# A change to a kernel

A Trainium2 kernel in raw Bass. Each change is traced through the code before it is run; then its result is given, and at the end why.

## The inputs

From the reference program:

~~~python
D_MODEL = 1024
BATCH = 1
SEQ = 1024
DEPTH = 1
N_MIXERS = 4
GROUP_W = D_MODEL // N_MIXERS
D_MIX = N_MIXERS * GROUP_W
NORM_EPS = 1e-6
POOL_WINDOWS = (2, 4, 8, 16)
POOL_CG = GROUP_W // 4
HEAD_DIM = 64
ATT_HEADS = GROUP_W // HEAD_DIM
ATT_KV_HEADS = 2
ATT_WINDOW = 128
ATT_BLOCK = 128
CONV_W = 3
RWKV_HEAD = 64
RWKV_HEADS = GROUP_W // RWKV_HEAD
LORA_W = 32
LORA_A = 32
LORA_V = 32
LORA_G = 64
RWKV_GN_EPS = 64e-5
N_A = GROUP_W
N_B = (ATT_HEADS + 2 * ATT_KV_HEADS) * HEAD_DIM
N_C = 3 * GROUP_W
N_D = 3 * GROUP_W + LORA_W + LORA_A + LORA_G
N_IN = N_A + N_B + N_C + N_D
N_GROUPS = 4
EXP_PER_GROUP = 8
N_EXPERTS = N_GROUPS * EXP_PER_GROUP
TOP_K_IN_GROUP = 2
D_EXPERT = 128
kernel_name = 'hybrid_parallel_heads_hmoe'
~~~

The reference program's inputs, by name, type and shape:

~~~text
x: float32 [1, 1024, 1024]
c: float32 [1, 1024]
w_ada: float32 [1, 1024, 6144]
b_ada: float32 [1, 6144]
norm1_g: float32 [1, 1024]
norm2_g: float32 [1, 1024]
w_in: float32 [1, 1024, 2432]
w_out: float32 [1, 1024, 1024]
pool_w: float32 [1, 4, 64, 64]
pool_scale: float32 [1, 256]
attn_sinks: float32 [1, 4]
conv_w: float32 [1, 3, 256]
rwkv_mu: float32 [1, 896]
rwkv_w0: float32 [1, 256]
rwkv_w2: float32 [1, 32, 256]
rwkv_a0: float32 [1, 256]
rwkv_a2: float32 [1, 32, 256]
rwkv_g2: float32 [1, 64, 256]
rwkv_k_k: float32 [1, 256]
rwkv_k_a: float32 [1, 256]
rwkv_r_k: float32 [1, 256]
rwkv_ln_g: float32 [1, 256]
rwkv_ln_b: float32 [1, 256]
rwkv_v0: float32 [0, 256]
rwkv_v1: float32 [0, 256, 32]
rwkv_v2: float32 [0, 32, 256]
moe_w_grp: float32 [1, 1024, 4]
moe_b_grp: float32 [1, 4]
moe_w_exp: float32 [1, 1024, 32]
moe_b_exp: float32 [1, 32]
moe_w_gate: float32 [1, 32, 1024, 128]
moe_w_up: float32 [1, 32, 1024, 128]
moe_w_down: float32 [1, 32, 128, 1024]
final_g: float32 [1024]
~~~

## The kernel

This version passes the check below. Parts that the changes do not touch are left out, as marked.

~~~python
# ... lines 1 to 4 stand in the diff
F32 = mybir.dt.float32
I32 = mybir.dt.int32
U32 = mybir.dt.uint32
ALU = mybir.AluOpType
ACT = mybir.ActivationFunctionType
AX = mybir.AxisListType
ds = bass.ds
P = 128
D = 1024
T = 1024
KD = D // P
NT = T // P
HD = 64
CH = 64
PAD = 16
TW = T + PAD
EPS = 1e-6
# ... lines 22 to 34 left out
ORDER = [B_Q, B_Q + 1, B_KEY, B_VAL, B_POOL, B_POOL + 1, *range(B_BG, NB), *range(B_R, B_POOL)]
# ... lines 36 to 38 left out
COL_POOL, COL_ATT, COL_CONV, COL_RWKV = 0, 256, 768, 1536
ZB = 7
R_ADA, R_G1, R_G2, R_MU, R_W0, R_A0, R_KK, R_KA, R_RK, R_LNG, R_LNB, R_PS, R_CW, NR = \
# ... lines 42 to 47 stand in the diff
    return (3, 5, 7, 8)[m]
class Chain:
    def __init__(self, eng, sem):
        self.eng, self.sem, self.base, self.n, self.loop = eng, sem, 0, 0, None
    def at(self):
        return self.base + self.n if self.loop is None else self.loop[0] * self.loop[1] + (self.base + self.n)
# ... lines 54 to 56 left out
    def wait(self):
        self.eng.wait_ge(self.sem, self.at())
    def step(self, ins):
        self.note(ins)
        self.wait()
    def enter(self, reg, per):
        self.base, self.n, self.loop = self.base + self.n, 0, (reg, per)
# ... lines 64 to 66 left out
        self.base, self.n, self.loop = self.base + per * turns, 0, None
def build(nc, w, out):
    ctx = ExitStack()
    with ctx:
        def sb(name, shape, dt=F32):
            return ctx.enter_context(nc.sbuf_tensor(name, shape, dt))
        def sem(name):
            return ctx.enter_context(nc.semaphore(name))
        PS = [ctx.enter_context(nc.psum_tensor(f"bank{i}", [P, 512], F32)) for i in range(8)]
        xn2_d = nc.dram_tensor("xn2_d", [T, D], F32, kind="Internal")
        y_d = nc.dram_tensor("y_d", [2 * T, D], F32, kind="Internal")
        REG_P = sb("REG_P", [P, NB * TW])
        REG_W = sb("REG_W", [P, 15360])
        REG_Y = sb("REG_Y", [P, 8192])
# ... lines 81 to 88 left out
        hT, o = area(REG_W, 0, KD, T)
        A_ATT = o
        xsq, o = area(REG_W, o, 2, D)
        xin, _ = area(REG_Y, 0, NT, D)
        A_WIN = 15360 - 2 * KD * P
        win, _ = area(REG_W, A_WIN, 2, KD, P)
        ada, _ = area(REG_P, 0, 4, KD, 512)
# ... lines 96 to 107 left out
        acc, o = area(REG_P, 4 * KD * 512, 4, 512)
# ... lines 109 to 154 left out
        x1, o = area(REG_P, 0, NT, D)
        xn2, o = area(REG_P, o, 2, D)
# ... lines 157 to 163 left out
        for reg, at in places:
# ... lines 165 to 174 left out
        fg, o = area(REG_Y, o, D)
# ... lines 176 to 198 left out
        yab = [area(REG_W, j * 2 * D, 2, D)[0] for j in range(NT - 1)] + [area(REG_P, NT * D, 2, D)[0]]
        ident = sb("ident", [P, P])
        bones = sb("bones", [P, P])
        tri = sb("tri", [P, P])
        ones = sb("ones", [P, P])
# ... lines 204 to 213 left out
        mhalf = sb("mhalf", [P, 8])
        prow = sb("prow", [NR, P])
        pc = sb("pc", [P, NR])
# ... lines 217 to 221 left out
        cc = sb("cc", [P, KD])
        ct = sb("ct", [P, KD])
        mod = sb("mod", [P, 48])
        s1 = sb("s1", [P, KD])
        s2 = sb("s2", [P, KD])
        hp = sb("hp", [P, 8])
        brk = sb("brk", [P, 2, P])
        gtb = sb("gtb", [P, 2, D])
        diag = sb("diag", [P, 2, P])
        b0 = sb("b0", [P, 2])
        ss = sb("ss", [P, 2])
        rs = sb("rs", [P, 2])
        mx = sb("mx", [P, 4])
        nm = sb("nm", [P, 4])
        es = sb("es", [P, 4])
        sm = sb("sm", [P, 4])
        rd = sb("rd", [P, 4])
        nrm = sb("nrm", [P, 8])
# ... lines 240 to 253 left out
        def mskb():
            return msk[:, :, :].rearrange("p a t -> p (a t)").unsqueeze(1).to_broadcast([P, 4, 2 * CH])
        def identb(n):
            return identq[:, :].unsqueeze(1).to_broadcast([P, n, CH])
        v = {n: w[n] for n in w}
        xd = v["x"].rearrange("b t d -> (b t) d")
# ... lines 260 to 266 stand in the diff
                 "w_go w_tanh w_lora w_th w_tha w_sg w_gg w_L w_exp w_sq w_ss w_nrm w_nrp w_nrt w_nrT w_nrb w_nbu "
                 "w_ops w_tok w_tka w_abp w_ab w_akp w_ak w_bl w_x1 w_xp w_xa w_xta w_t1p w_t1 w_x2p w_x2t w_w1p w_w1 w_uzp w_uz "
                 "w_rgp w_G w_re w_pre w_hp w_S w_yp w_y w_mean w_yc w_bonp w_bon w_yT "
                 "wo_ld xr_ld op_ps op_x1 op_xn op_tp op_ta op_td op_lg op_lgd "
# ... lines 271 to 273 left out
                 "rt_c rt_e1 rt_e2 rt_oh f_go ov_go f_x2 f_o").split()
        s = {n: sem(n) for n in names}
        s_ada = [sem(f"ld_ada{i}") for i in range(4)]
# ... lines 277 to 284 left out
        ada_v = v["w_ada"].rearrange("l (p k) n -> (l p) k n", k=KD)
# ... lines 286 to 291 left out
        def _(sp):
            def row(n, r, k):
                return sp.dma_start(prow[r:r + k, :], v[n])
            sp.dma_start(cc[:, :], v["c"].rearrange("b (p k) -> (b p) k", k=KD)).then_inc(s["ld_c"], 16)
            def load_ada(b):
                sp.dma_start(ada[:, b], ada_v[:, :, b * 512:(b + 1) * 512]).then_inc(s_ada[b], 16)
# ... lines 298 to 314 stand in the diff
                    for n in range(2):
                        c0 = COL_ATT + (b - B_Q + 2 * n) * HD
# ... lines 317 to 331 left out
            sp.wait_ge(s["const_ready"], 1)
# ... lines 333 to 338 left out
            sp.dma_start(sink[:, :], v["attn_sinks"].to_broadcast([P, 4])).then_inc(s["ld_misc"], 16)
            sp.dma_start(rbias[:, 0:GROUPS], v["moe_b_grp"].to_broadcast([P, GROUPS])).then_inc(s["ld_misc"], 16)
            sp.dma_start(rbias[:, GROUPS:], v["moe_b_exp"].to_broadcast([P, E])).then_inc(s["ld_misc"], 16)
            sp.dma_start(wr[:, :, 0:GROUPS], v["moe_w_grp"].rearrange("l (k p) n -> (l p) k n", p=P)).then_inc(s["ld_misc"], 16)
            sp.dma_start(wr[:, :, GROUPS:], v["moe_w_exp"].rearrange("l (k p) n -> (l p) k n", p=P)).then_inc(s["ld_misc"], 16)
            for i in range(2):
                sp.dma_start(gtb[:, i], v["b_ada"][:, (2 + 3 * i) * D:(3 + 3 * i) * D].to_broadcast([P, D])).then_inc(s["ld_misc"], 16)
            sp.wait_ge(s["acc_ready"], 4)
            for i in range(2, NB):
                sp.wait_ge(s["proj_ps"], i - 1)
                load_win(i)
                for h in range(2 * (i - 4), 2 * (i - 4) + 2) if 4 <= i < 12 else ():
                    if h >= 2:
                        sp.wait_ge(s["acb_ready"], h - 1)
                    sp.dma_start(adb[:, h % 2], ada_v[:, :, 2048 + h * 256:2304 + h * 256]).then_inc(s_ada[h % 2], 16)
# ... lines 354 to 357 left out
            for j in range(NT):
                sp.dma_start(x1[:, j], xd[j * P:(j + 1) * P, :]).then_inc(s["xr_ld"], 16)
            def load_expert(u, e, done):
                for dst, src in ((wg, wg_v), (wu, wu_v), (wd, wd_v)):
                    if isinstance(e, int):
                        sp.dma_start(dst[u], src[:, e]).then_inc(done, 16)
                    else:
                        sp.dma_start(dst[u].unsqueeze(1), src[:, ds(e, 1)]).then_inc(done, 16)
            for e in range(5):
                load_expert(e, e, s_w[e])
            for j in range(NT):
                sp.wait_ge(s["op_xn"], j + 1)
                sp.dma_start(xn2_d[j * P:(j + 1) * P, :], xn2[:, j % 2]).then_inc(s_st[j % 2], 16)
# ... lines 371 to 373 left out
            sp.dma_start(fg, v["final_g"].rearrange("(o n) -> o n", o=1).to_broadcast([P, D])).then_inc(s["xr_ld"], 16)
# ... lines 375 to 388 left out
            for j in range(NT):
                for n in range(2):
                    sp.dma_start(yab[j][:, n], y_d[n * T + j * P:n * T + (j + 1) * P, :]).then_inc(s_w[j], 16)
            for j in range(NT):
                sp.wait_ge(s["f_o"], j + 1)
                sp.dma_start(outd[j * P:(j + 1) * P, :], yab[j][:, 0]).then_inc(s_fo, 16)
            sp.wait_ge(s_fo, 16 * NT)
        @block.gpsimd
        def _(gp):
            ch = Chain(gp, s["chain_pool"])
            def keep(o_, in_, pattern, base, cm, op=ALU.is_ge, fill=0.0):
                ch.step(gp.affine_select(out=o_, in_=in_, compare_op=op, fill=fill, base=base, pattern=pattern,
                                         channel_multiplier=cm))
            ch.note(gp.memset(ident[:, :], 0.0))
            ch.note(gp.memset(pw[:, :, :], 0.0))
            ch.note(gp.memset(bones[:, :], 0.0))
            ch.step(gp.memset(ones[:, :], 1.0))
            keep(ident[:, :], ident[:, :], [[-1, P]], 0, 1, ALU.not_equal, 1.0)
            ch.note(gp.memset(bones[0:64, 0:64], 1.0))
            ch.step(gp.memset(bones[64:P, 64:P], 1.0))
            gp.memset(mhalf[:, :], -0.5).then_inc(s["const_ready"], 1)
            gp.wait_ge(s["const_ready"], 1)
# ... lines 411 to 420 stand in the diff
            ch.step(gp.memset(lmf, 0.0))
            for l in range(6):
# ... lines 423 to 427 left out
            for c in range(2):
# ... lines 429 to 431 left out
                ch.step(gp.tensor_copy(identq[rr, :], ident[rr, rr]))
            ch.step(gp.iota(disti, pattern=[[1, 2 * P]], base=-P, channel_multiplier=-1))
# ... lines 434 to 450 left out
            gp.wait_ge(s["sh_ps"], 1)
# ... lines 452 to 458 left out
            for c in range(2):
                u = pT[:, B_POOL + c]
                src, dst, steps = u, pm1, 2 + 2 * c
                for n in range(steps):
# ... lines 463 to 470 left out
                    src, dst = dst, (pm2 if dst is pm1 else pm1)
# ... lines 472 to 487 left out
            def turn(m):
                for l in range(1, 6):
# ... lines 490 to 493 left out
                    gp.tensor_tensor(bl[:, l % 2], ab[:, :, 0, :], lmask[:, l:l + 1, :].to_broadcast([P, 8, CH]), ALU.mult)\
# ... lines 495 to 499 left out
            norm_power(front_norm(0))
            for m in range(TURNS):
# ... lines 502 to 508 stand in the diff
            gp.wait_ge(s_st[0], 16 * NT // 2)
            gp.wait_ge(s_st[1], 16 * NT // 2)
# ... lines 511 to 515 left out
            def pause():
                ch.note(gp.tensor_tensor(junk[:, :], mhalf[:, 0:1], mhalf[:, 0:1], ALU.mult))
# ... lines 518 to 563 left out
                gp.wait_ge(s["ov_sc"], i * 16 + 16)
                gather_overflow(i + (E + 1))
                gp.sem_inc(s["ov_go"], 1)
# ... lines 567 to 573 stand in the diff
                return pe.matmul(o_, l, r, start=start, stop=stop, skip_group_check=True)
            def columns(out_, sums, n):
                for q in range(n):
                    last = mm(out_[:, q:q + 1], sums[:, q * P:(q + 1) * P], ones[:, 0:1])
                return last
# ... lines 579 to 609 stand in the diff
            def shift_columns():
                for b in range(2):
                    pe.wait_ge(s["acc_ready"], b + 3)
                    last = columns(PS[7][:, 4 * b:4 * b + 4], acc[:, b], 4)
                last.then_inc(s["sh_ps"], 1)
            def shifted_out(i):
                pe.wait_ge(s["sh_ready"], 1)
                for k in range(KD):
                    last = mm(PS[6 - i][:, 0:1], win[:, i, k, :], mod[:, M_SH1 + k:M_SH1 + k + 1], k == 0, k == KD - 1)
                last.then_inc(s["proj_ps"], 1)
            def second_block():
                pe.wait_ge(s_win[1], 32)
                for k in range(KD):
# ... lines 623 to 626 left out
                    for h in range(2):
                        last = mm(PS[2 + h][:, :], win[:, 1, k, :], hT[:, k, h * 512:(h + 1) * 512], k == 0, k == KD - 1)
                    last.then_inc(s["proj_k"], 1)
                shifted_out(1)
            def project(par, loads, done, mid=None, shifted=False):
                pe.wait_ge(s_win[par], loads)
                if done is not None:
                    pe.wait_ge(s["proj_act"], done)
                    pe.wait_ge(s["proj_dve"], done)
                for k in range(KD):
# ... lines 637 to 643 stand in the diff
            def scores(nb):
                first = isinstance(nb, int) and nb == 0
                k0 = 1 if first else 0
                ks = slice(nb * P + (PAD - P * (1 - k0)), nb * P + PAD + P) if isinstance(nb, int) else \
# ... lines 648 to 652 left out
                for h in range(4):
                    last = mm(PS[4 + h // 2][:, (h % 2) * 256 + k0 * P:(h % 2) * 256 + 256], qz[:, h, :], pT[:, B_KEY, ks])
# ... lines 655 to 660 left out
            def flip_probs(nb, par, nxt=True):
                k0 = 1 if isinstance(nb, int) and nb == 0 else 0
# ... lines 663 to 670 left out
            def outputs(nb, par):
                k0 = 1 if isinstance(nb, int) and nb == 0 else 0
# ... lines 673 to 700 left out
            def beside(g, u, gates):
# ... lines 702 to 786 left out
            def pairs(left, m, done):
                for n in range(2):
                    for hh in range(2):
                        at = (n * 2 + hh) * P
# ... lines 791 to 801 left out
            def turn(m):
# ... lines 803 to 867 left out
                for n in range(2):
                    for hh in range(2):
                        at = (n * 2 + hh) * HD
# ... lines 871 to 879 left out
                for n in range(2):
                    for hh in range(2):
                        at = (n * 2 + hh) * HD
# ... lines 883 to 892 left out
                for c in range(2):
                    wait("w_G", 2, c + 1)
                    wait("w_re", 2, c + 1)
                    for n in range(2):
                        for h in range(4):
                            i, at = n * 4 + h, (n * 2 + h // 2) * HD
# ... lines 899 to 905 left out
                for n in range(2):
                    for c in range(2):
# ... lines 908 to 910 left out
                        for h in range(4):
                            at = (n * 2 + h // 2) * HD
                            last = mm(PS[2 + c][hb(h), at:at + HD], G[hb(h), n, c, h // 2, :], S[hb(h), i % 5, h // 2, :], False, True)
                        last.then_inc(s["w_hp"], 1)
                        for h in range(4):
                            at = (n * 2 + h // 2) * HD
# ... lines 917 to 943 left out
            for j in range(NT):
                if j + 1 < NT:
                    out_main(j + 1)
                pe.wait_ge(s["op_xn"], j + 1)
# ... lines 948 to 964 left out
            mm(PS[7][:, 256:256 + NT * E], ones[:, :], flat).then_inc(s["rt_pos"], 1)
# ... lines 966 to 1011 left out
        def _(act):
            def fn(o_, i_, f=ACT.Copy, **kw):
                return act.activation(o_, i_, f, **kw)
            act.wait_ge(s["ld_c"], 16)
            fn(ct[:, :], cc[:, :], ACT.Tanh, scale=0.5).then_inc(s["silu_t"], 1)
            def square(j):
# ... lines 1018 to 1040 stand in the diff
                    pT[:, ds(blk, 1), PAD:PAD + 512].rearrange("p o t -> p (o t)")
                if blk is None and i in MIXED:
                    b = ORDER[i]
                    fn(dst, PS[2 * par][:, :], scale=om[:, b:b + 1]).then_inc(s["proj_act"], 1)
                else:
                    fn(dst, PS[2 * par][:, :]).then_inc(s["proj_act"], 1)
            def queries(nb):
                first = isinstance(nb, int) and nb == 0
                k0 = 1 if first else 0
                tok = slice(nb * P + PAD, nb * P + PAD + P) if isinstance(nb, int) else ds(nb * P + PAD, P)
                at = slice(nb * P + PAD - P * (1 - k0), nb * P + PAD + P) if isinstance(nb, int) else ds(nb * P + (PAD - P), 2 * P)
# ... lines 1052 to 1057 left out
                fn(vs[:, k0 * P:], pT[:, B_VAL, at]).then_inc(s["att_q"], 1)
            def values(nb, par):
                k0 = 1 if isinstance(nb, int) and nb == 0 else 0
                act.wait_ge(s["att_vps"], nb + 1)
                fn(vt[:, par, k0:, :], PS[6][:, k0 * P:256].rearrange("p (a b) -> p a b", b=P)).then_inc(s["att_v"], 1)
            def exps(nb, par):
                k0 = 1 if isinstance(nb, int) and nb == 0 else 0
# ... lines 1065 to 1067 left out
                fn(es[:, :], es[:, :], ACT.Exp).then_inc(s["att_p"], 1)
            def flipped(nb):
                k0 = 1 if isinstance(nb, int) and nb == 0 else 0
# ... lines 1071 to 1074 left out
            for i in range(2):
                act.wait_ge(s["b0_ready"], i + 1)
                fn(pT[:, ORDER[i], PAD:PAD + 512], PS[2 * i][:, :], ACT.Identity, bias=b0[:, i:i + 1]).then_inc(s["proj_act"], 1)
# ... lines 1078 to 1099 left out
            for i in range(4):
                c, h = i // 2, i % 2
                act.wait_ge(s["pool_ps"], c + 1)
                fn(yT[:, c, h * 512:(h + 1) * 512], PS[6 + h][:, :], scale=pc[:, R_PS + c:R_PS + c + 1]).then_inc(s["pool_y"], 1)
# ... lines 1104 to 1107 left out
            def squash(m):
# ... lines 1109 to 1115 left out
                fn(lt[64:128, :], z6[64:128, :], ACT.Tanh, scale=0.5).then_inc(s["w_tanh"], 1)
                for p in range(2):
                    last = fn(sq[:, p], pT[:, B_K + p, PAD + m * W2:PAD + (m + 1) * W2], ACT.Square,
                              scale=pc[:, R_KK + p:R_KK + p + 1])
                last.then_inc(s["w_sq"], 1)
            def rates(m):
                for i, (dst, done) in enumerate(((lw, "w_th"), (aa, "w_tha"))):
                    act.wait_ge(s["w_lora"], 3 * m + i + 1)
                    for p in range(2):
                        last = fn(dst[:, p], PS[6 + i][:, p * W2:(p + 1) * W2], ACT.Tanh, scale=0.5,
                                  bias=hp[:, 2 * i + p:2 * i + p + 1])
                    last.then_inc(s[done], 1)
            def out_gate(m):
                act.wait_ge(s["w_lora"], 3 * m + 3)
                fn(gg[:, m % 3].rearrange("p a t -> p (a t)"), PS[7][:, :]).then_inc(s["w_gg"], 1)
            def decays(m):
# ... lines 1132 to 1134 left out
                fn(iP, Lc, ACT.Exp, scale=-1.0).then_inc(s["w_exp"], 1)
            def squares(m):
                act.wait_ge(s["w_yc"], m + 1)
                fn(sqt, yb, ACT.Square).then_inc(s["w_sq"], 1)
            def turn(m):
# ... lines 1140 to 1142 left out
                for i, (dst, bank) in enumerate(((bt, 2), (kt, 3), (vt_, 2))):
                    wait("w_tok", 4, i + 1)
                    fn(dst.rearrange("p n d -> p (n d)"), PS[bank][:, :]).then_inc(s["w_tka"], 1)
                wait("w_tok", 4, 4)
                fn(wk[:, :, 1, :], PS[3][:, :].rearrange("p (i d) -> p i d", d=HD)).then_inc(s["w_tka"], 1)
                for n in range(2):
                    wait("w_xp", 2, n + 1)
                    fn(xx[:, 4 * n:4 * n + 4, :], PS[2 + n][:, 0:256].rearrange("p (h t) -> p h t", h=4)).then_inc(s["w_xa"], 1)
# ... lines 1151 to 1153 left out
                fn(wk[:, :, 0, :], PS[6][:, :].rearrange("p (i d) -> p i d", d=HD)).then_inc(s["w_w1"], 1)
# ... lines 1155 to 1169 left out
                for n in range(2):
                    wait("w_uzp", 2, n + 1)
                    fn(uz[:, 4 * n:4 * n + 4].rearrange("p h a d -> p (h a d)"), PS[n][:, :], scale=-1.0).then_inc(s["w_uz"], 1)
                if more:
                    decays(m + 1)
                for i in range(4):
                    n, c = i // 2, i % 2
                    wait("w_hp", 4, i + 1)
                    for p in range(2):
                        at = (n * 2 + p) * HD
                        last = fn(S[:, (4 * m + i + 1) % 5, p, :], PS[2 + c][:, at:at + HD], scale=pend[:, m % 2, p, i:i + 1])
                    last.then_inc(s["w_S"], 1)
                    if n == 1:
                        wait("w_yp", 2, c + 1)
                        fn(yb.rearrange("p q (n c t) -> p n q c t", n=2, c=2)[:, :, :, c, :],
# ... lines 1185 to 1192 left out
            def modulated(dst, j, count, tr, done, bank=4):
                act.wait_ge(s[tr], count)
                for k in range(4):
                    last = fn(dst[:, k, :], PS[bank][:, k * P:(k + 1) * P], ACT.Identity, scale=s2[:, k:k + 1],
                              bias=mod[:, M_SH2 + k:M_SH2 + k + 1])
# ... lines 1198 to 1204 stand in the diff
            act.wait_ge(s["rt_e1"], 2)
            fn(small["e2"], small["e2"], ACT.Exp).then_inc(s["rt_e2"], 1)
            act.wait_ge(s["rt_n"], 1)
# ... lines 1208 to 1212 left out
            def hidden(e, par, pre="m_", free=True):
# ... lines 1214 to 1216 left out
                fn(th[:, par, :], PS[2 + par][:, 0:P], ACT.Tanh, scale=0.5).then_inc(s[pre + "th"], 1)
# ... lines 1218 to 1223 left out
            n_ov = act.value_load(idy[0:1, 0:1], min_val=1, max_val=OVT)
            with act.Fori(0, n_ov) as i:
                modulated(xt[:, 0], 0, i + (E + 1), "m_tx", "m_xa", 0)
                hidden(i + E, 0, free=False)
            for j in range(NT):
# ... lines 1229 to 1235 stand in the diff
            tt, ts, stt = dve.tensor_tensor, dve.tensor_scalar, dve.scalar_tensor_tensor
            def flat3(ap):
                return ap.rearrange("p a t -> p (a t)")
            dve.wait_ge(s["ld_c"], 16)
# ... lines 1240 to 1277 stand in the diff
            ch.note(ts(hp[:, 0:4], pc[:, R_W0:R_W0 + 4], 0.5, None, ALU.mult))
            ch.note(ts(hp[:, 4:6], pc[:, R_KA:R_KA + 2], 0.5, None, ALU.mult))
            ch.note(ts(hp[:, 6:8], pc[:, R_KA:R_KA + 2], -0.5, 1.0, ALU.mult, ALU.add))
# ... lines 1281 to 1302 stand in the diff
            dve.wait_ge(s["sh_ps"], 1)
            tt(mod[:, 0:8], PS[7][:, 0:8], pc[:, 0:8], ALU.add).then_inc(s["sh_ready"], 1)
# ... lines 1305 to 1311 stand in the diff
            dve.wait_ge(s["sel_ready"], 1)
            dve.reciprocal(rc16[:, :, :], rc16[:, :, :]).then_inc(s["rt_c"], 1)
            def projected(i, par, blk=None):
                dve.wait_ge(s["proj_ps"], i + 1)
                dst = pT[:, ORDER[i], PAD + 512:PAD + 1024] if blk is None else \
                    pT[:, ds(blk, 1), PAD + 512:PAD + 1024].rearrange("p o t -> p (o t)")
                if blk is not None or i not in MIXED:
                    dve.tensor_copy(dst, PS[2 * par + 1][:, :]).then_inc(s["proj_dve"], 1)
                    return
                b = ORDER[i]
                mu = pc[:, R_MU + b:R_MU + b + 1]
                ch.step(ts(dst, PS[2 * par + 1][:, :], om[:, b:b + 1], None, ALU.mult))
# ... lines 1324 to 1326 left out
                stt(hi, PS[2 * par + 1][:, 0:511], mu, hi, ALU.mult, ALU.add).then_inc(s["proj_dve"], 1)
# ... lines 1328 to 1331 left out
            def softmax(nb, par):
                k0 = 1 if isinstance(nb, int) and nb == 0 else 0
# ... lines 1334 to 1342 left out
                ts(nm[:, :], mx[:, :], -1.0, None, ALU.mult).then_inc(s["att_nm"], 1)
# ... lines 1344 to 1349 left out
            def flipped(nb):
                k0 = 1 if isinstance(nb, int) and nb == 0 else 0
# ... lines 1352 to 1354 left out
            dve.wait_ge(s["ss_ready"], NT)
            dve.wait_ge(s["hT_tr"], NT)
# ... lines 1357 to 1360 left out
            for i in range(2):
                dve.wait_ge(s["b0_ready"], i + 1)
                ts(pT[:, ORDER[i], PAD + 512:PAD + 1024], PS[2 * i + 1][:, :], b0[:, i:i + 1], None, ALU.add).then_inc(s["proj_dve"], 1)
# ... lines 1364 to 1366 left out
            def half_blocks(n, loads):
                if not isinstance(n, int) or n >= 1:
                    dve.wait_ge(s["mod2_ps"], n)
                for par in range(2):
                    dve.wait_ge(s_ada[par], loads)
                    summed(acb[:, par], adb[:, par], "acb_ready")
            def gate_columns(n):
                dve.wait_ge(s["mod2_ps"], n + 1)
                dst = gtb[:, n // 6, (n % 2) * 512:(n % 2 + 1) * 512]
                tt(dst, dst, PS[6][:, :], ALU.add).then_inc(s["mod2_ready"], 1)
            def mod_columns(n):
                dve.wait_ge(s["mod2_ps"], n + 1)
                tt(mod[:, ds(n * 4 + 16, 4)], PS[6][:, 0:4], pc[:, ds(n * 4 + 16, 4)], ALU.add).then_inc(s["mod2_ready"], 1)
# ... lines 1380 to 1423 left out
            def sigmoid(m):
                dve.wait_ge(s["w_tanh"], m + 1)
                ts(lt[64:128, :], lt[64:128, :], 0.5, 0.5, ALU.mult, ALU.add).then_inc(s["w_sg"], 1)
# ... lines 1427 to 1463 left out
            def centred(m):
                dve.wait_ge(s["w_mean"], m + 1)
                stt(flat3(yb), PS[5][:, :], -1.0 / HD, flat3(yb), ALU.mult, ALU.add).then_inc(s["w_yc"], 1)
# ... lines 1467 to 1476 left out
            def turn(m):
# ... lines 1478 to 1516 left out
                for c in range(2):
                    wait("w_rgp", 2, c + 1)
                    tt(G[:, :, c].rearrange("p n q d -> p n q d"), PS[2 + c][:, 256:512].rearrange("p (n q d) -> p n q d", n=2, q=2),
                       identq[:, :].unsqueeze(1).unsqueeze(1).to_broadcast([P, 2, 2, CH]), ALU.add).then_inc(s["w_G"], 1)
# ... lines 1521 to 1545 left out
            def modulated(dst, count, tr, done, bank=5):
                dve.wait_ge(s[tr], count)
                for k in range(4, KD):
                    last = ts(dst[:, k, :], PS[bank][:, (k - 4) * P:(k - 3) * P], s2[:, k:k + 1],
                              mod[:, M_SH2 + k:M_SH2 + k + 1], ALU.mult, ALU.add)
                last.then_inc(s[done], 1)
            for j in range(NT):
                dve.wait_ge(s["op_ps"], j + 1)
                if j >= 2:
                    dve.wait_ge(s_st[j % 2], 16 * (j // 2))
                for h in range(2):
                    ch.note(tt(xn2[:, j % 2, h * 512:(h + 1) * 512], PS[2 * (j % 2) + h][:, :], gtb[:, 0, h * 512:(h + 1) * 512],
# ... lines 1558 to 1564 stand in the diff
                dve.wait_ge(s["op_lg"], j + 1)
                tt(lg[:, j], PS[6][:, 0:GROUPS + E], rbias[:, :], ALU.add).then_inc(s["op_lgd"], 1)
            dve.wait_ge(s["op_lgd"], NT)
            q = small
            def b3(ap, n):
                return ap.unsqueeze(2).to_broadcast([P, NT, n])
            def row3(ap, n):
                return ap.unsqueeze(1).to_broadcast([P, NT, n])
            L = lg[:, :, 0:GROUPS]
            X = lg[:, :, GROUPS:]
            def pick(vals, n, top, where, hot):
# ... lines 1576 to 1578 left out
                ch.step(ts(key, key, -64.0, 64.0, ALU.mult, ALU.add))
# ... lines 1580 to 1598 left out
            ch.step(dve.tensor_reduce(q["gp"], rt["gb"], AX.X, ALU.add))
# ... lines 1600 to 1620 left out
            ts(idy[:, 0:1], rt["ci"][:, E - 1:E], 1.0, None, ALU.max).then_inc(s["rt_n"], 1)
            sides = [(rt["oh1"], q["i1"], q["g1"], q["q1"], q["b1"], q["c1"], rt["tmp"]),
                     (rt["oh2"], q["i2"], q["g2"], q["q2"], q["b2"], q["c2"], rt["ky"])]
            def step(f):
                for n, side in enumerate(sides):
                    ch.note(f(n, *side))
                ch.wait()
# ... lines 1628 to 1647 left out
            for c in range(4):
                r = slice(4 * c, 4 * c + 4)
                tt(lanes[:, r], i128.unsqueeze(1).to_broadcast([P, 4, CAP]),
                   tif[:, 1, r].unsqueeze(2).to_broadcast([P, 4, CAP]), ALU.is_equal).then_inc(s["rt_hot"], 1)
# ... lines 1652 to 1666 left out
            def hidden(e, par, pre="m_", free=True):
# ... lines 1668 to 1671 left out
                stt(ac[:, par, :], a1[:, par, :], 0.5, PS[2 + par][:, P:2 * P], ALU.mult, ALU.mult).then_inc(s[pre + "act"], 1)
# ... lines 1673 to 1696 left out
            def sums(j):
                dve.wait_ge(s_w[j], 48 * (E // RING) + 32)
                ch.step(tt(x1[:, j], x1[:, j], yab[j][:, 0], ALU.add))
                tt(x1[:, j], x1[:, j], yab[j][:, 1], ALU.add).then_inc(s["f_x2"], 1)
# ... lines 1701 to 1707 stand in the diff
                dve.wait_ge(s["f_x2"], j + 1)
                stt(yab[j][:, 0], x1[:, j], rs[:, j % 2:j % 2 + 1], fg, ALU.mult, ALU.mult).then_inc(s["f_o"], 1)
_INS = ["x", "c", "w_ada", "b_ada", "norm1_g", "norm2_g", "w_in", "w_out", "pool_w", "pool_scale", "attn_sinks", "conv_w",
        "rwkv_mu", "rwkv_w0", "rwkv_w2", "rwkv_a0", "rwkv_a2", "rwkv_g2", "rwkv_k_k", "rwkv_k_a", "rwkv_r_k", "rwkv_ln_g",
        "rwkv_ln_b", "moe_w_grp", "moe_b_grp", "moe_w_exp", "moe_b_exp", "moe_w_gate", "moe_w_up", "moe_w_down", "final_g"]
def kernel(**inputs):
    import numpy as _np
    import concourse.bacc as _bacc
    from concourse import mybir as _mybir
    from concourse.bass_utils import run_bass_kernel_spmd as _run
# ... lines 1718 to 1723 left out
    out = nc.dram_tensor("out_dram", (1, T, D), F32, kind="ExternalOutput").ap()
# ... lines 1725 to 1727 left out
~~~

## The check

Each version is built for the chip and then run in the instruction-level simulator with its race detector on. The run must end, and the outputs must be finite and agree with the reference within bounds. A version can fail by a data race, a semaphore race, a deadlock, NaN or inf, wrong values, a read of memory that it has not written, or a refusal by the build. The simulator fills memory that was never written with NaN and refuses most reads of bytes that still belong to an earlier tile.

## Change 1, to the kernel above

~~~diff
--- before.py
+++ after.py
@@ -1,4 +1,5 @@
 from contextlib import ExitStack
+import math
 import numpy as np
 import concourse.bass as bass
 from concourse import mybir
@@ -42,6 +43,8 @@
     0, 48, 56, 64, 71, 73, 75, 77, 79, 81, 83, 85, 87, 93
 M_SH1, M_SC1, M_GT1, M_SH2, M_SC2, M_GT2 = 0, 8, 16, 24, 32, 40
 TURNS = NT // 2
+ROOT = 1.0 / math.isqrt(D)
+assert math.isqrt(D) ** 2 == D
 def front_norm(m):
     return (1, 2, 4, 6)[m]
 def tail_norm(m):
@@ -260,7 +263,7 @@
         outd = out.rearrange("b t d -> (b t) d")
         names = ("ld_c ld_prm ld_misc const_ready sel_ready chain_pool chain_dve  "
                  "prm_t prm_ready silu_t mod1_ps mod1_ready mod2_ps mod2_ready "
-                 "ss_ready ms_ready rstd_ready xn_ready hT_tr hT_act hT_dve sh_ps sh_ready b0_ready "
+                 "ss_ready ld_ada3h rstd_ready xn_ready hT_tr hT_lo hT_hi sh_ps sh_ready b0_ready "
                  "proj_k proj_ps proj_act proj_dve pad_ready acc_ready acb_ready "
                  "att_q att_qk att_vps att_v  att_nm att_p att_pn att_tp att_tpa att_tpd att_o att_y "
                  "pool_d pool_ps pool_y conv_y  "
@@ -298,17 +301,18 @@
             def load_x(j):
                 sp.dma_start(xin[:, 2 * j:2 * j + 2], xd[2 * j * P:2 * (j + 1) * P, :].rearrange("(n p) d -> p n d", p=P))                    .then_inc(s_x[j], 16)
             load_x(0)
+            load_x(1)
             load_ada(2)
-            load_x(1)
+            load_x(2)
             rows = [("b_ada", R_ADA, 48), ("norm1_g", R_G1, 8), ("norm2_g", R_G2, 8), ("rwkv_mu", R_MU, 7),
                     ("rwkv_w0", R_W0, 2), ("rwkv_a0", R_A0, 2), ("rwkv_k_k", R_KK, 2), ("rwkv_k_a", R_KA, 2),
                     ("rwkv_r_k", R_RK, 2), ("rwkv_ln_g", R_LNG, 2), ("rwkv_ln_b", R_LNB, 2), ("pool_scale", R_PS, 2)]
             for name, r, k in rows:
                 sp.dma_start(prow[r:r + k, :], v[name].rearrange("l (r n) -> (l r) n", n=P)).then_inc(s["ld_prm"], 16)
             sp.dma_start(prow[R_CW:R_CW + 6, :], v["conv_w"].rearrange("l c (r n) -> (l c r) n", n=P)).then_inc(s["ld_prm"], 16)
-            load_ada(3)
-            load_x(2)
             load_x(3)
+            sp.dma_start(ada[:, 3, 0:4], ada_v[:, 0:4, 3 * 512:4 * 512]).then_inc(s_ada[3], 16)
+            sp.dma_start(ada[:, 3, 4:8], ada_v[:, 4:8, 3 * 512:4 * 512]).then_inc(s["ld_ada3h"], 16)
             def load_win(i):
                 b, u = ORDER[i], i % 2
                 if B_Q <= b < B_KEY:
@@ -411,10 +415,17 @@
             def power(out_, in_, n, ready, done, count):
                 gp.wait_ge(s[ready], count)
                 gp.tensor_tensor(out_, in_, mhalf[:, 0:n], ALU.pow).then_inc(s[done], 1)
-            def rstd(j):
-                power(rs[:, j % 2:j % 2 + 1], ss[:, j % 2:j % 2 + 1], 1, "ms_ready", "rstd_ready", j + 1)
+            def rstd(j, phase):
+                gp.wait_ge(s["ss_ready"], phase * NT + j + 1)
+                gp.scalar_tensor_tensor(rs[:, j % 2:j % 2 + 1], ss[:, j % 2:j % 2 + 1], EPS, mhalf[:, 0:1], ALU.add, ALU.pow)\
+                    .then_inc(s["rstd_ready"], 1)
             for j in range(NT):
-                rstd(j)
+                rstd(j, 0)
+                gp.wait_ge(s["rstd_ready"], j + 1)
+                if j >= 2:
+                    gp.wait_ge(s["hT_tr"], j - 1)
+                gp.affine_select(out=diag[:, j % 2], in_=rs[:, j % 2:j % 2 + 1].to_broadcast([P, P]), compare_op=ALU.is_equal,
+                                 fill=0.0, base=0, pattern=[[-1, P]], channel_multiplier=1).then_inc(s["xn_ready"], 1)
             keep(tri[:, :], ones[:, :], [[1, P]], -1, -1)
             keep(mskf[:, 1, :], ones[:, :], [[1, P]], 0, -1)
             ch.step(gp.tensor_copy(mskf[:, 0, :], tri[:, :]))
@@ -502,7 +513,7 @@
                 turn(m)
             norm_power(tail_norm(TURNS - 1))
             for j in range(NT):
-                power(rs[:, j % 2:j % 2 + 1], ss[:, j % 2:j % 2 + 1], 1, "ms_ready", "rstd_ready", NT + j + 1)
+                rstd(j, 1)
             gp.wait_ge(s["op_ps"], NT)
             ch.step(gp.memset(xg, 0.0))
             gp.wait_ge(s["rt_ld"], 1)
@@ -567,7 +578,7 @@
             gp.wait_ge(s_sc[1], 16 * E // 2)
             gp.sem_inc(s["f_go"], 1)
             for j in range(NT):
-                power(rs[:, j % 2:j % 2 + 1], ss[:, j % 2:j % 2 + 1], 1, "ms_ready", "rstd_ready", 2 * NT + j + 1)
+                rstd(j, 2)
         @block.tensor
         def _(pe):
             def mm(o_, l, r, start=True, stop=True):
@@ -579,31 +590,35 @@
             def x_columns(j):
                 pe.wait_ge(s["xn_ready"], j + 1)
                 if j >= 2:
-                    pe.wait_ge(s["hT_act"], j - 1)
-                    pe.wait_ge(s["hT_dve"], j - 1)
+                    pe.wait_ge(s["hT_lo"], j - 1)
+                    pe.wait_ge(s["hT_hi"], j - 1)
                 for k in range(KD):
                     last = mm(PS[2 * (j % 2) + k // 4][:, (k % 4) * P:(k % 4 + 1) * P], xin[:, j, k * P:(k + 1) * P],
                               diag[:, j % 2, :])
                 last.then_inc(s["hT_tr"], 1)
             pe.wait_ge(s["const_ready"], 1)
-            for j in range(4):
+            for j in range(5):
                 x_columns(j)
             pe.wait_ge(s["ld_prm"], 16 * 13)
             pe.transpose(PS[7][:, 0:NR], prow[:, :], ident[0:NR, 0:NR]).then_inc(s["prm_t"], 1)
             pe.wait_ge(s["acc_ready"], 1)
             columns(PS[6][:, 8:12], acc[:, 2], 4)
-            x_columns(4)
-            x_columns(5)
+            for j in range(5, NT):
+                x_columns(j)
+            pe.wait_ge(s["ld_ada3h"], 16)
+            for q in range(4):
+                for k in range(KD - 2, KD):
+                    mm(PS[6][:, 12 + q:13 + q], ada[:, 3, k, q * P:(q + 1) * P], cc[:, k:k + 1], k == KD - 2, False)
             pe.wait_ge(s["acc_ready"], 2)
-            columns(PS[6][:, 12:16], acc[:, 3], 4).then_inc(s["mod1_ps"], 1)
-            x_columns(6)
-            x_columns(7)
+            for q in range(4):
+                last = mm(PS[6][:, 12 + q:13 + q], acc[:, 3, q * P:(q + 1) * P], ones[:, 0:1], False, True)
+            last.then_inc(s["mod1_ps"], 1)
             def first_block():
                 pe.wait_ge(s_win[0], 32)
-                pe.wait_ge(s["hT_act"], NT)
-                pe.wait_ge(s["hT_dve"], NT)
+                pe.wait_ge(s["hT_lo"], NT)
+                pe.wait_ge(s["hT_hi"], NT)
                 for k in range(KD):
-                    pe.wait_ge(s["hT_act" if k % 2 else "hT_dve"], NT + k // 2 + 1)
+                    pe.wait_ge(s["hT_lo" if k % 2 else "hT_hi"], NT + k // 2 + 1)
                     for h in range(2):
                         last = mm(PS[h][:, :], win[:, 0, k, :], hT[:, k, h * 512:(h + 1) * 512], k == 0, k == KD - 1)
                     last.then_inc(s["proj_k"], 1)
@@ -637,7 +652,7 @@
                     if k == KD // 2 and mid is not None:
                         mid()
                     if shifted:
-                        pe.wait_ge(s["hT_act" if k % 2 else "hT_dve"], NT + KD // 2 + k // 2 + 1)
+                        pe.wait_ge(s["hT_lo" if k % 2 else "hT_hi"], NT + KD // 2 + k // 2 + 1)
                     for h in range(2):
                         last = mm(PS[2 * par + h][:, :], win[:, par, k, :], hT[:, k, h * 512:(h + 1) * 512], k == 0, k == KD - 1)
                 last.then_inc(s["proj_ps"], 1)
@@ -1018,23 +1033,26 @@
                 act.wait_ge(s_x[j // 2], 16)
                 if j >= 2:
                     act.wait_ge(s["rstd_ready"], j - 1)
-                fn(xsq[:, j % 2], xin[:, j], ACT.Square, accum_out=ss[:, j % 2:j % 2 + 1]).then_inc(s["ss_ready"], 1)
+                fn(xsq[:, j % 2], xin[:, j], ACT.Square, scale=ROOT, accum_out=ss[:, j % 2:j % 2 + 1]).then_inc(s["ss_ready"], 1)
             square(0)
             square(1)
             for j in range(NT):
                 if j + 2 < NT:
                     square(j + 2)
                 act.wait_ge(s["hT_tr"], j + 1)
-                fn(hT[:, 0:4, j * P:(j + 1) * P], PS[2 * (j % 2)][:, :].rearrange("p (k t) -> p k t", k=4)).then_inc(s["hT_act"], 1)
+                fn(hT[:, 0:4, j * P:(j + 1) * P], PS[2 * (j % 2)][:, :].rearrange("p (k t) -> p k t", k=4)).then_inc(s["hT_lo"], 1)
+                if j >= NT - 2:
+                    fn(hT[:, 4:8, j * P:(j + 1) * P], PS[2 * (j % 2) + 1][:, :].rearrange("p (k t) -> p k t", k=4))\
+                        .then_inc(s["hT_hi"], 1)
             act.wait_ge(s["mod1_ready"], 1)
-            act.wait_ge(s["hT_act"], NT)
-            act.wait_ge(s["hT_dve"], NT)
+            act.wait_ge(s["hT_lo"], NT)
+            act.wait_ge(s["hT_hi"], NT)
             for k in range(1, KD, 2):
-                fn(hT[:, k], hT[:, k], scale=s1[:, k:k + 1]).then_inc(s["hT_act"], 1)
+                fn(hT[:, k], hT[:, k], scale=s1[:, k:k + 1]).then_inc(s["hT_lo"], 1)
             act.wait_ge(s["sh_ready"], 1)
             for k in range(1, KD, 2):
                 act.wait_ge(s["proj_k"], KD + k + 1)
-                fn(hT[:, k], hT[:, k], ACT.Identity, bias=mod[:, M_SH1 + k:M_SH1 + k + 1]).then_inc(s["hT_act"], 1)
+                fn(hT[:, k], hT[:, k], ACT.Identity, bias=mod[:, M_SH1 + k:M_SH1 + k + 1]).then_inc(s["hT_lo"], 1)
             def projected(i, par, blk=None):
                 act.wait_ge(s["proj_ps"], i + 1)
                 dst = pT[:, ORDER[i], PAD:PAD + 512] if blk is None else \
@@ -1198,7 +1216,7 @@
                 last.then_inc(s[done], 1)
             for j in range(NT):
                 act.wait_ge(s["op_x1"], j + 1)
-                fn(xn2[:, j % 2], x1[:, j], ACT.Square, accum_out=ss[:, j % 2:j % 2 + 1]).then_inc(s["ss_ready"], 1)
+                fn(xn2[:, j % 2], x1[:, j], ACT.Square, scale=ROOT, accum_out=ss[:, j % 2:j % 2 + 1]).then_inc(s["ss_ready"], 1)
                 modulated(h2T, j, j + 1, "op_tp", "op_ta")
             act.wait_ge(s["rt_e1"], 1)
             fn(rt["gb"], rt["ga"], ACT.Exp).then_inc(s["rt_e2"], 1)
@@ -1229,7 +1247,7 @@
                 act.wait_ge(s["f_x2"], j + 1)
                 if j >= 2:
                     act.wait_ge(s["rstd_ready"], 2 * NT + j - 1)
-                fn(yab[j][:, 1], x1[:, j], ACT.Square, accum_out=ss[:, j % 2:j % 2 + 1]).then_inc(s["ss_ready"], 1)
+                fn(yab[j][:, 1], x1[:, j], ACT.Square, scale=ROOT, accum_out=ss[:, j % 2:j % 2 + 1]).then_inc(s["ss_ready"], 1)
         @block.vector
         def _(dve):
             ch = Chain(dve, s["chain_dve"])
@@ -1240,38 +1258,30 @@
             dve.wait_ge(s["silu_t"], 1)
             ch.step(ts(ct[:, :], ct[:, :], 0.5, 0.5, ALU.mult, ALU.add))
             ch.step(tt(cc[:, :], cc[:, :], ct[:, :], ALU.mult))
-            def mean_square(j, phase):
-                dve.wait_ge(s["ss_ready"], phase * NT + j + 1)
-                ts(ss[:, j % 2:j % 2 + 1], ss[:, j % 2:j % 2 + 1], 1.0 / D, EPS, ALU.mult, ALU.add).then_inc(s["ms_ready"], 1)
-            def scaled(j):
-                mean_square(j, 0)
-                dve.wait_ge(s["rstd_ready"], j + 1)
-                if j >= 2:
-                    dve.wait_ge(s["hT_tr"], j - 1)
-                ts(diag[:, j % 2], ident[:, :], rs[:, j % 2:j % 2 + 1], None, ALU.mult).then_inc(s["xn_ready"], 1)
             def columns(j):
                 dve.wait_ge(s["hT_tr"], j + 1)
                 dve.tensor_copy(hT[:, 4:8, j * P:(j + 1) * P], PS[2 * (j % 2) + 1][:, :].rearrange("p (k t) -> p k t", k=4))\
-                    .then_inc(s["hT_dve"], 1)
-            def summed(dst, src, done, beside=()):
-                ch.step(ts(dst, src[:, 0], cc[:, 0:1], None, ALU.mult))
-                for k in range(1, KD):
-                    for at, f in beside:
-                        if at == k:
-                            f()
-                    last = stt(dst, src[:, k], cc[:, k:k + 1], dst, ALU.mult, ALU.add)
-                    if k < KD - 1:
-                        ch.step(last)
-                last.then_inc(s[done], 1)
-            dve.wait_ge(s["const_ready"], 1)
-            scaled(0)
-            scaled(1)
+                    .then_inc(s["hT_hi"], 1)
+            def summed(dst, src, done, k0=0, k1=KD):
+                for k in range(k0, k1):
+                    if k == 0:
+                        ch.step(ts(dst, src[:, 0], cc[:, 0:1], None, ALU.mult))
+                    else:
+                        last = stt(dst, src[:, k], cc[:, k:k + 1], dst, ALU.mult, ALU.add)
+                        if k < KD - 1:
+                            ch.step(last)
+                        else:
+                            last.then_inc(s[done], 1)
             columns(0)
+            dve.wait_ge(s_ada[2], 16)
+            summed(acc[:, 2], ada[:, 2], "acc_ready", 0, 2)
             columns(1)
-            dve.wait_ge(s_ada[2], 16)
-            summed(acc[:, 2], ada[:, 2], "acc_ready", [(4, lambda: scaled(2)), (6, lambda: scaled(3))])
+            summed(acc[:, 2], ada[:, 2], "acc_ready", 2, 4)
             columns(2)
+            summed(acc[:, 2], ada[:, 2], "acc_ready", 4, 6)
             columns(3)
+            summed(acc[:, 2], ada[:, 2], "acc_ready", 6, 8)
+            columns(4)
             dve.wait_ge(s["prm_t"], 1)
             dve.tensor_copy(pc[:, :], PS[7][:, 0:NR]).then_inc(s["prm_ready"], 1)
             dve.wait_ge(s["prm_ready"], 1)
@@ -1281,22 +1291,20 @@
             ch.note(ts(om[:, :], pc[:, R_MU:R_MU + ZB], -1.0, 1.0, ALU.mult, ALU.add))
             for p in range(2):
                 ch.note(ts(brk[:, p, :], bones[:, :], pc[:, R_RK + p:R_RK + p + 1], None, ALU.mult))
+            columns(5)
             dve.wait_ge(s_ada[3], 16)
-            summed(acc[:, 3], ada[:, 3], "acc_ready", [(4, lambda: scaled(4)), (6, lambda: scaled(5))])
-            columns(4)
-            columns(5)
-            scaled(6)
-            scaled(7)
-            columns(6)
+            summed(acc[:, 3], ada[:, 3], "acc_ready", 0, 4)
+            dve.wait_ge(s["ld_ada3h"], 16)
+            summed(acc[:, 3], ada[:, 3], "acc_ready", 4, 5)
+            stt(acc[:, 3], ada[:, 3, 5], cc[:, 5:6], acc[:, 3], ALU.mult, ALU.add).then_inc(s["acc_ready"], 1)
             dve.wait_ge(s["mod1_ps"], 1)
             ch.step(tt(mod[:, 8:16], PS[6][:, 8:16], pc[:, 8:16], ALU.add))
             stt(s1[:, :], mod[:, M_SC1:M_SC1 + 8], 1.0, pc[:, R_G1:R_G1 + 8], ALU.add, ALU.mult).then_inc(s["mod1_ready"], 1)
-            columns(7)
             dve.wait_ge(s["mod1_ready"], 1)
-            dve.wait_ge(s["hT_act"], NT)
-            dve.wait_ge(s["hT_dve"], NT)
+            dve.wait_ge(s["hT_lo"], NT)
+            dve.wait_ge(s["hT_hi"], NT)
             for k in range(0, KD, 2):
-                ts(hT[:, k], hT[:, k], s1[:, k:k + 1], None, ALU.mult).then_inc(s["hT_dve"], 1)
+                ts(hT[:, k], hT[:, k], s1[:, k:k + 1], None, ALU.mult).then_inc(s["hT_hi"], 1)
             for b in range(2):
                 dve.wait_ge(s_ada[b], 16)
                 summed(acc[:, b], ada[:, b], "acc_ready")
@@ -1305,7 +1313,7 @@
             dve.wait_ge(s["sh_ready"], 1)
             for k in range(0, KD, 2):
                 dve.wait_ge(s["proj_k"], KD + k + 1)
-                ts(hT[:, k], hT[:, k], mod[:, M_SH1 + k:M_SH1 + k + 1], None, ALU.add).then_inc(s["hT_dve"], 1)
+                ts(hT[:, k], hT[:, k], mod[:, M_SH1 + k:M_SH1 + k + 1], None, ALU.add).then_inc(s["hT_hi"], 1)
             for n in range(2):
                 dve.wait_ge(s["proj_ps"], n + 1)
                 dve.tensor_copy(b0[:, n:n + 1], PS[6 - n][:, 0:1]).then_inc(s["b0_ready"], 1)
@@ -1558,7 +1566,6 @@
                                ALU.mult))
                 ch.wait()
                 tt(x1[:, j], x1[:, j], xn2[:, j % 2], ALU.add).then_inc(s["op_x1"], 1)
-                mean_square(j, 1)
                 dve.wait_ge(s["rstd_ready"], NT + j + 1)
                 ts(xn2[:, j % 2], x1[:, j], rs[:, j % 2:j % 2 + 1], None, ALU.mult).then_inc(s["op_xn"], 1)
                 modulated(h2T, j + 1, "op_tp", "op_td")
@@ -1701,7 +1708,6 @@
             sums(0)
             sums(1)
             for j in range(NT):
-                mean_square(j, 2)
                 if j + 2 < NT:
                     sums(j + 2)
                 dve.wait_ge(s["rstd_ready"], 2 * NT + j + 1)
~~~

### Trace

1. Hunks in order.
- `import math`; `ROOT = 1.0 / math.isqrt(D)`, 1/32, with an assert.
- Names: `ms_ready` goes; `ld_ada3h`, `hT_lo`, `hT_hi` come; `hT_act` and `hT_dve` go.
- SP: x loads are reordered; `ada[:, 3]` is loaded in two halves, on `s_ada[3]` and `ld_ada3h`.
- Pool: `rstd(j, phase)` reads `ss`, writes `rs[:, j % 2]` by add and pow; `affine_select` writes `diag[:, j % 2]`.
- Pool phases 1 and 2 call `rstd(j, 1)` and `rstd(j, 2)`.
- PE: tile order of `x_columns`; k = 6, 7 of ada block 3 go into PS[6] columns 12 to 15, then `acc[:, 3]`.
- PE: renamed waits in `first_block` and `project`.
- ACT: squares scaled; tiles 6 and 7 also evacuate the upper half and increment `hT_hi`.
- DVE: `mean_square` and `scaled` are removed, `summed` is split, `columns(6)` and `columns(7)` are removed, increments are renamed.
- DVE in the later phases: both `mean_square` calls are removed.

2. Is the arithmetic of the norm kept? Sum of (x/32)^2 equals the sum divided by 1024, and Pool adds `EPS` and raises to `mhalf` = -0.5. `ROOT` is exact. The value is the one formerly formed. The operands of the new Pool instruction are all SBUF, `[P, 1]`. The Trainium skill does not say whether this engine takes that two-operation form; no printed fact refuses it.

3. Does `affine_select` make a diagonal? The predicate is p - i == 0, which keeps `rs` there and fills 0.0 elsewhere. The earlier `ident` call uses the same expression with `not_equal`, fill 1.0. Before it stands `gp.wait_ge(s["rstd_ready"], j + 1)`. For `diag` reuse, j = 2 waits `hT_tr` >= 1 and j = 7 waits >= 6, which are the completed readers of tiles 0 and 5. Diagonal reuse is ordered.

4. DVE loses its `const_ready` wait, yet `brk` reads `bones`. DVE waits `prm_t` first, from a PE that waited `const_ready`, and the Pool chain completed the bones writes before that. This read stays ordered.

5. Phase 0 use of `ss`: `square(j)` waits `rstd_ready` >= j - 1, so `rstd(j - 2)` has read its slot. For j = 2 that is 1, for j = 7 it is 6. `rs` is written and read on Pool alone here. Each core serves its own partitions, so the cross-core warning does not apply; Pool's waits on `rstd_ready` order these uses.

6. Who increments `hT_hi`? DVE runs `columns(0)` to `columns(5)`, six increments. ACT adds one for j = 6 and one for j = 7. The total is 8 = NT, which closes the waits for `NT`. The intermediate waits need more care, since two engines now feed one count.

7. PE in `x_columns(j)` waits `hT_hi` >= j - 1 before overwriting PS[2 * (j % 2) + 1].
- j = 2: >= 1, satisfied only by DVE `columns(0)`.
- j = 6: >= 5, the five DVE increments for tiles 0 to 4; ACT cannot have incremented, since tile 6 is not yet multiplied.
- j = 7: >= 6, meant to be DVE's `columns(5)`, which reads PS[3].

8. Can ACT supply that sixth increment? `x_columns(6)` needs only five, and raises `hT_tr` to 7. ACT at j = 6 waits `hT_tr` >= 7, copies PS[0] and PS[1], and does `.then_inc(s["hT_hi"], 1)`. Nothing in this path waits for `columns(5)`. DVE reaches `columns(5)` only after `prm_t`, the copy of `pc`, the `hp`, `om` and `brk` work. Thus the count can be 6 from DVE tiles 0 to 4 plus ACT tile 6, with `columns(5)` still outstanding. PE then passes and writes PS[3] under the reader. `hT_lo` >= 6 concerns PS[2] only. ACT's increment for tile 6 is also unordered with PE's wait even on a schedule where DVE is quicker. This is a semaphore race, with a PSUM race behind it.

9. Does the new accumulation in PS[6] hold? For q = 0, k = 6 starts and k = 7 adds in column 12. For q = 1, k = 6 has start true in column 13. The Trainium skill's PSUM page says that a first matmul clears the bits of the whole bank in the written quadrants, not just its columns. So after q = 3 only column 15 has its bit set. Then `mm(PS[6][:, 12 + q:13 + q], acc[:, 3, ...], ones[:, 0:1], False, True)` overwrites columns 12, 13, 14 and adds only in 15. Three quarters of this block lose the k = 6, 7 contribution. Columns 8 to 11 keep their data, since nothing accumulates there afterwards. Those scales enter `s1`, so the values are wrong on every schedule, visible at the final comparison.

10. The `acc[:, 3]` split itself: DVE adds k 0 to 4 with chained steps, then k = 5 increments `acc_ready`. PE waits `ld_ada3h` before reading k = 6, 7. `cc` was finished before `acc_ready` 1. The load order is sound.

11. Phase 1: `rstd(j, 1)` waits `ss_ready` of the square, which waits `op_x1` j + 1. DVE issues that after `op_xn` of j - 1, having waited `rstd_ready` NT + j. `ss` and `rs` slots are free by then. This phase stays ordered.

12. Phase 2, j = 2: DVE runs `sums(2)` in iteration 0, before the final `stt(yab[0]..., rs[:, 0:1], ...)`. ACT's `square(2)` needs `f_x2` >= 3 and `rstd_ready` >= 2 * NT + 1. Pool's `rstd(2, 2)` then needs only `ss_ready` and overwrites `rs[:, 0:1]`. Nothing makes it await the DVE reader of tile 0. Formerly `mean_square(2, 2)` sat on DVE after that reader. The same holds for j = 7 against tile 5. This is a data race, but near the kernel's end.

13. Deadlock? `acc_ready` 1 comes before DVE `columns(4)`, and PE's first five tiles need at most `hT_hi` >= 3. The parameter transpose follows, then tiles 5 to 7 with their evacuations. No cycle appears.

14. Three faults stand: the mixed count on `hT_hi` at tile 7, the lost partial sums in PS[6], and the `rs` overwrite in the last phase. The first is met earliest with the race detector on, and is structural in the ordering rather than a matter of timing. The wrong values would show only after the run, and the `rs` race lies much later. The forecast is a semaphore race on `hT_hi`, with a data race the nearest alternative label.

Verdict before the run: it fails with a semaphore race (chance of passing: 3 in 100).

### Result

The version was refused by the build.

~~~text
ValueError: I-403: Engine Pool is invalid for TensorScalarPtr instruction. Must be DVE. A scalar_tensor_tensor runs only on the Vector engine (DVE), and the compiler refuses the program. Use nc.vector.scalar_tensor_tensor
  line 1731, in kernel: build(nc, args, out)
  line 400, in build: @block.gpsimd
  line 423, in _: rstd(j, 0)
  line 420, in rstd: gp.scalar_tensor_tensor(rs[:, j % 2:j % 2 + 1], ss[:, j % 2:j % 2 + 1], EPS, mhalf[:, 0:1], ALU.add, ALU.pow)\
~~~

## Trying a fix

The build refuses `scalar_tensor_tensor` on Pool, a form that only DVE takes. Lines 420 and 423 are the call inside `rstd` and the phase 0 call of it; 400 is the Pool block and 1731 the call of `build`. The change set it off by folding the add of `EPS` and the power into one Pool instruction, which all three phases share. The repair must form both on Pool without returning `mean_square` to DVE. `tensor_tensor` already runs there with `ALU.pow`, so an `EPS` column and two such calls suffice, with a wait between them. Pool's own further increments of `const_ready` give that wait. The races of steps 8 and 12 and the lost sums of step 9 lie behind this refusal and are mended too, with `rs` reuse ordered in phase 0.

~~~diff
--- before.py
+++ after.py
@@ -216,4 +216,5 @@
         cnti = sb("cnti", [P, PAD], I32)
         mhalf = sb("mhalf", [P, 8])
+        epsb = sb("epsb", [P, 1])
         prow = sb("prow", [NR, P])
         pc = sb("pc", [P, NR])
@@ -411,4 +412,5 @@
             ch.note(gp.memset(bones[0:64, 0:64], 1.0))
             ch.step(gp.memset(bones[64:P, 64:P], 1.0))
+            ch.step(gp.memset(epsb[:, :], EPS))
             gp.memset(mhalf[:, :], -0.5).then_inc(s["const_ready"], 1)
             gp.wait_ge(s["const_ready"], 1)
@@ -418,11 +420,14 @@
             def rstd(j, phase):
                 gp.wait_ge(s["ss_ready"], phase * NT + j + 1)
-                gp.scalar_tensor_tensor(rs[:, j % 2:j % 2 + 1], ss[:, j % 2:j % 2 + 1], EPS, mhalf[:, 0:1], ALU.add, ALU.pow)\
+                gp.tensor_tensor(ss[:, j % 2:j % 2 + 1], ss[:, j % 2:j % 2 + 1], epsb[:, 0:1], ALU.add)\
+                    .then_inc(s["const_ready"], 1)
+                gp.wait_ge(s["const_ready"], phase * NT + j + 2)
+                gp.tensor_tensor(rs[:, j % 2:j % 2 + 1], ss[:, j % 2:j % 2 + 1], mhalf[:, 0:1], ALU.pow)\
                     .then_inc(s["rstd_ready"], 1)
             for j in range(NT):
+                if j >= 2:
+                    gp.wait_ge(s["hT_tr"], j - 1)
                 rstd(j, 0)
                 gp.wait_ge(s["rstd_ready"], j + 1)
-                if j >= 2:
-                    gp.wait_ge(s["hT_tr"], j - 1)
                 gp.affine_select(out=diag[:, j % 2], in_=rs[:, j % 2:j % 2 + 1].to_broadcast([P, P]), compare_op=ALU.is_equal,
                                  fill=0.0, base=0, pattern=[[-1, P]], channel_multiplier=1).then_inc(s["xn_ready"], 1)
@@ -579,4 +584,6 @@
             gp.sem_inc(s["f_go"], 1)
             for j in range(NT):
+                if j >= 2:
+                    gp.wait_ge(s["f_o"], j - 1)
                 rstd(j, 2)
         @block.tensor
@@ -607,9 +614,8 @@
                 x_columns(j)
             pe.wait_ge(s["ld_ada3h"], 16)
+            pe.wait_ge(s["acc_ready"], 2)
             for q in range(4):
                 for k in range(KD - 2, KD):
                     mm(PS[6][:, 12 + q:13 + q], ada[:, 3, k, q * P:(q + 1) * P], cc[:, k:k + 1], k == KD - 2, False)
-            pe.wait_ge(s["acc_ready"], 2)
-            for q in range(4):
                 last = mm(PS[6][:, 12 + q:13 + q], acc[:, 3, q * P:(q + 1) * P], ones[:, 0:1], False, True)
             last.then_inc(s["mod1_ps"], 1)
@@ -1043,4 +1049,5 @@
                 fn(hT[:, 0:4, j * P:(j + 1) * P], PS[2 * (j % 2)][:, :].rearrange("p (k t) -> p k t", k=4)).then_inc(s["hT_lo"], 1)
                 if j >= NT - 2:
+                    act.wait_ge(s["hT_hi"], j)
                     fn(hT[:, 4:8, j * P:(j + 1) * P], PS[2 * (j % 2) + 1][:, :].rearrange("p (k t) -> p k t", k=4))\
                         .then_inc(s["hT_hi"], 1)
~~~

Every Pool call in `rstd` is now a form the kernel already uses. ACT adds to `hT_hi` only after DVE's six, each PS[6] column finishes before the next start, and `f_o` guards `rs`. The new waits close no cycle that the printed lines show. Risks are space for one more `[P, 1]` tensor, a left-out increment of `const_ready`, and a refusal of `affine_select` with `is_equal` over a broadcast input. A pass is more likely than not. Chance of passing: 76 in 100.

The patched version passed the check.

The run confirms that the build takes both `tensor_tensor` calls on Pool and that the whole passes; it was not run on a chip. The refusal is cured. No run tested the hunks for steps 8, 9 and 12 alone. The matmuls of k = 6 and 7 lose their place ahead of the `acc_ready` wait, and phase 0 awaits `hT_tr` before `rstd`, where after it was the change's place. A column of `rs` per tile could replace the `f_o` wait.

## Why change 1 failed

The rule comes from the message: `scalar_tensor_tensor` runs only on the Vector engine. It is applied while the Pool block is built, so no wait, count or bank was ever tried. Before the change the arithmetic was shared out: the Vector engine did `mean_square` with `ts`, Pool did only the power with `tensor_tensor`, and the printed `stt` calls all go through `dve.scalar_tensor_tensor`.

On a chip. The build refuses this version, so no program exists and nothing reaches a chip.

The trace in hindsight. Step 2 met the deciding line and stopped short: it left open whether Pool takes the two-operation form, and step 14 then left the question out of the ranking. Before the run, the printed code offered a hint only: every visible Pool compute call is a `memset`, `iota`, `tensor_copy`, `affine_select` or `tensor_tensor`, and each `stt` is the Vector engine's. A refusal at build time precedes any race, so step 14's forecast of a semaphore race was false, and its list of three faults lacked the one that decided the run.

The other faults follow from the code and the PSUM page, but no run showed them.
- Steps 7 and 8, the mixed `hT_hi` count: the patched version has `act.wait_ge(s["hT_hi"], j)`, so the sixth increment can only be the Vector engine's.
- Step 9, the bits of PS[6] cleared: the patched version finishes each column's three matmuls before the next column's start flag.
- Step 12, the `rs` overwrite: Pool now waits `f_o` >= j - 1 before it writes that slot again.

To carry over. When a change fuses two operations into one instruction on another engine, settle first whether that engine accepts that instruction at all; `scalar_tensor_tensor` is for the Vector engine only, and such a refusal comes before any race or wrong value.
